# A change to a kernel

A Trainium2 kernel in Tile. Each change is traced through the code before it is run; then its result is given, and at the end why.

## The inputs

From the reference program:

~~~python
D_MODEL = 2048
BATCH = 1
SEQ = 256
DEPTH = 2
N_A = DEPTH // 2
N_B = DEPTH - N_A
N_HEADS = 16
HEAD_DIM = D_MODEL // N_HEADS
CONV_WIDTH = 3
D_FF = 4 * D_MODEL
BLOCK_Q = 128
NORM_EPS = 1e-6
kernel_name = "yoco_shortconv_stickbreaking_sandwich"
_drawn_inputs = setup_inputs
def setup_inputs(seed: int = 0) -> dict:
    key = jax.random.key(seed)
    ks = jax.random.split(key, 16)
    D = D_MODEL
    f32 = jnp.float32
    def nrm(k, shape, fan_in):
        return jax.random.normal(k, shape, f32) * (fan_in ** -0.5)
    def gain(k, shape):
        return 1.0 + 0.02 * jax.random.normal(k, shape, f32)
    return {
        "x": jax.random.normal(ks[0], (BATCH, SEQ, D), f32),
        "a_w_in": nrm(ks[1], (N_A, D, 3 * D), D),
        "a_conv_w": nrm(ks[2], (N_A, CONV_WIDTH, D), CONV_WIDTH),
        "a_w_out": nrm(ks[3], (N_A, D, D), D),
        "kv_norm_g": gain(ks[4], (D,)),
        "w_kv": nrm(ks[5], (D, 2 * D), D),
        "b_w_q": nrm(ks[6], (N_B, D, D), D),
        "b_w_o": nrm(ks[7], (N_B, D, D), D),
        "mix_pre_g": gain(ks[8], (DEPTH, D)),
        "mix_post_g": gain(ks[9], (DEPTH, D)),
        "mlp_pre_g": gain(ks[10], (DEPTH, D)),
        "mlp_post_g": gain(ks[11], (DEPTH, D)),
        "mlp_w_up": nrm(ks[12], (DEPTH, D, D_FF), D),
        "mlp_w_down": nrm(ks[13], (DEPTH, D_FF, D), D_FF),
    }
def setup_inputs(seed=0):
    import zlib
    import numpy as np
    out = dict(_drawn_inputs(seed))
    spreads = {}
    factors = {'kv_norm_g': 17.354, 'mix_post_g': 2.961, 'mlp_pre_g': 3.238, 'mlp_post_g': 3.686}
    for name, (base, spread) in spreads.items():
        noise = np.random.default_rng([zlib.crc32(name.encode()), seed]).standard_normal(out[name].shape)
        drawn = base * np.exp(spread * noise) if base else spread * noise
        out[name] = __import__('jax').numpy.asarray(drawn.astype(out[name].dtype))
    for name, factor in factors.items():
        out[name] = (out[name] * factor).astype(out[name].dtype)
    return out
~~~

## The kernel

This version passes the check below. Parts that the changes do not touch are left out, as marked.

~~~python
import numpy as np
import concourse.bass as bass
import concourse.tile as tile
from concourse import mybir
from concourse._compat import with_exitstack
F32 = mybir.dt.float32
F32R = mybir.dt.float32r
AF = mybir.ActivationFunctionType
ALU = mybir.AluOpType
P = 128
D = 2048
T = 256
NB = T // P
KD = D // P
FF = 4 * D
NH = 16
EPS = 1e-6
LEAD = 6
CH = 8
CW = CH * P
HALF = CW // 2
EDGE = 4
FIRST = 2
QUARTERS = FF // D
PAIRS = KD // 2
SLOTS = {"raw": 6, "rt": 2, "r2": 2, "hi": 6, "lo": 5, "x8": 8, "x4": 8, "c2": 12}
DMA_US = 0.0034
PROD = 0.681
LATER = 14.0
TABLES = {AF.Sqrt: "sqrt_and_others", AF.Exp: "exp_and_others", AF.Ln: "natural_log"}
IN_N = [j * KD + i for i in range(KD) for j in range(3)]
IN_ORDER = [(k, n) for k in range(KD) for n in IN_N[:LEAD]] + [(k, n) for n in IN_N[LEAD:] for k in range(KD)]
G_MIX0, G_KV, G_MIX1, G_C0, G_C1, G_C2, G_MLP0, G_MLP1 = range(8)
NG = 8
B_POST0, B_MPOST0, B_POST1, B_MPOST1 = range(4)
class Buf:
    def __init__(self, cls, shape, dt, name, bank=None):
        self.cls, self.shape, self.dt, self.name, self.bank = cls, shape, dt, name, bank
        self.slot = self.tile = self.home = self.closed = None
        self.writes, self.reads, self.users, self.owner = [], [], [], None
    def col(self, a=0, b=None):
        b = self.shape[1] if b is None else b
        return View(self, [(a, b)], lambda t: t[:, a:b])
    def view(self, spans, ap):
        return View(self, spans, ap)
class View:
    def __init__(self, buf, spans, ap):
        self.buf, self.spans, self.ap = buf, spans, ap
    def w(self):
        return self.ap(self.buf.tile)
    def r(self):
        t = self.ap(self.buf.tile)
        return t.bitcast(F32) if self.buf.dt == F32R else t
    def as3(self, pattern, **sizes):
        return View(self.buf, self.spans, lambda t: self.ap(t).rearrange(pattern, **sizes))
    def bc(self, n):
        return View(self.buf, self.spans, lambda t: self.ap(t).unsqueeze(1).to_broadcast([P, n, self.spans[0][1] - self.spans[0][0]]))
    def on(self, f):
        return View(self.buf, self.spans, lambda t: f(self.ap(t)))
class Task:
    __slots__ = (
        "eng", "dur", "fn", "preds", "succs", "left", "est", "deadline", "allocs", "frees", "start", "end",
        "seq", "kb", "table", "side", "due", "ideal", "begun", "heirs",
    )
class Plan:
    SEM = 0.18
    OVERLAP = {"DVE": 0.08, "ACT": 0.09}
    def __init__(self, slots):
        self.slots = slots
        self.tasks = []
        self.clock = 0.0
        self.banks = [None] * 8
        self.fifo = {c: [] for c in slots}
    def task(self, eng, dur, fn, reads=(), writes=(), side=False, soon=None, kb=0.0, table=None, own=(), after=()):
        t = Task()
        t.eng, t.dur, t.fn, t.seq = eng, dur, fn, len(self.tasks)
        t.begun, t.heirs = set(), []
        t.preds, t.succs, t.allocs, t.kb, t.table, t.side = set(after), [], [], kb, table, side
        t.due = self.clock + soon if soon is not None else None
        t.ideal = self.clock
        t.start = t.end = None
        for v in reads:
            b = v.buf
            for a, z, w in b.writes:
                if any(a < q and p < z for p, q in v.spans):
                    t.preds.add(w)
            if not b.home:
                b.reads += [(p, q, t) for p, q in v.spans]
            b.users.append(t)
        for b in own:
            self._own(b, t)
        for v in writes:
            b = v.buf
            if b.home and b.name == "dump":
                continue
            if b.owner is None:
                self._own(b, t)
            else:
                for p, q in v.spans:
                    for a, z, w in b.writes + b.reads:
                        if a < q and p < z:
                            t.preds.add(w)
            for p, q in v.spans:
                b.writes = [e for e in b.writes if not (p <= e[0] and e[1] <= q)]
                b.reads = [e for e in b.reads if not (p <= e[0] and e[1] <= q)]
                b.writes.append((p, q, t))
            b.users.append(t)
        for v in (*reads, *writes):
            assert not v.buf.closed, v.buf.name
            if v.buf.owner.__class__ is Task:
                t.begun.add(v.buf.owner)
        t.preds.discard(t)
        t.begun -= t.preds
        t.begun.discard(t)
        for p in t.preds:
            p.succs.append(t)
        for p in t.begun:
            p.heirs.append(t)
        self.tasks.append(t)
        if eng == "PE":
            self.clock += dur
        return t
    def _own(self, b, t):
        b.owner = t
        t.allocs.append(b)
        if b.bank is not None:
            old = self.banks[b.bank]
            if old is not None:
                t.preds.update(old.users)
                old.closed = True
            self.banks[b.bank] = b
        elif b.cls is not None:
            self.fifo[b.cls].append(b)
    def place(self):
        tasks, sem = self.tasks, self.SEM
        for t in reversed(tasks):
            d = t.ideal if t.eng == "PE" and not t.side else (t.due if t.due is not None else t.ideal + 25.0)
            for s in t.succs:
                d = min(d, s.deadline - t.dur - sem)
            t.deadline = d
            t.left = len(t.preds) + len(t.begun)
            t.est = 0.0
        free = {c: [(0.0, i) for i in range(n)] for c, n in self.slots.items()}
        live = {}
# ... lines 145 to 147 left out
        turn = {c: 0 for c in self.slots}
        ready = {e: [] for e in ("PE", "DVE", "ACT", "SP", "POOL")}
        main = [t for t in tasks if t.eng == "PE" and not t.side]
        nxt = 0
        avail = {e: 0.0 for e in ready}
# ... lines 153 to 175 left out
        def free_to_go(x):
            lst = ready[x.eng]
            i = len(lst)
            if x.eng == "SP":
                i = 0
                while i < len(lst) and lst[i].deadline <= x.deadline:
                    i += 1
            lst.insert(i, x)
        while done < len(tasks):
# ... lines 185 to 233 left out
            for b in t.allocs:
                if b.bank is None and b.cls is not None:
                    free[b.cls].sort()
                    _, b.slot = free[b.cls].pop(0)
# ... lines 238 to 240 left out
            for x in t.succs:
                x.left -= 1
                lat = sem if x.eng != e or t.kb else 0.0
                if x.eng == "PE" and x.side:
                    lat += 0.35
                x.est = max(x.est, t.end + lat)
# ... lines 247 to 253 left out
            for b in t.frees:
                live[b] -= 1
                last_use[b] = max(last_use.get(b, 0.0), t.end)
                if not live[b] and b.bank is None and b.cls is not None:
                    free[b.cls].append((last_use[b] + sem, b.slot))
                    free[b.cls].sort()
        self.order = sorted(order, key=lambda t: (t.start, t.seq))
        self.span = max(t.end for t in tasks)
    def settle(self):
        for t in self.tasks:
            t.frees = []
        seen = set()
        for t in self.tasks:
            for b in t.allocs:
                if b in seen:
                    continue
                seen.add(b)
                for u in set(b.users):
                    u.frees.append(b)
def seven(stage, i, q, j):
    if stage == "up":
        return UP_SEVEN if (q, j) != (0, 0) else ()
    if stage == "dn":
        return DN_SEVEN if (q, j) != (QUARTERS - 1, 1) else ()
    return ()
UP_SEVEN = (0, 1, 2)
DN_SEVEN = (0, 1, 2, 4)
SUMS_BY_DMA = ()
@with_exitstack
def trunk(ctx, tc, x, xT, vecs, rows, ws, hs, out):
    nc = tc.nc
    ctx.enter_context(tc.manual_schedule(engines=None))
    const = ctx.enter_context(tc.tile_pool(name="const", bufs=1))
    pages = ctx.enter_context(tc.tile_pool(name="pages", bufs=1))
    psum = ctx.enter_context(tc.tile_pool(name="ps", bufs=1, space=bass.MemoryType.PSUM))
    plan = Plan(SLOTS)
    def home(shape, dt, name):
        b = Buf(None, shape, dt, name)
        b.home = True
        b.tile = const.tile(shape, dt, name=name)
        return b
    def page(cls, shape, dt, name):
        return Buf(cls, shape, dt, name)
    def bank(i, name):
        return Buf("ps", [P, 512], F32, name, bank=i)
    gv = home([P, NG, KD], F32, "gv")
    eps = home([P, 1], F32, "eps")
    mean = home([P, P], F32, "mean")
    ones = home([P, P], F32, "ones")
    later = home([P, P], F32, "later")
    causal = home([P, P], F32, "causal")
    ident = home([P, P], F32, "ident")
    later_r = home([P, P], F32R, "later_r")
    ones_r = home([P, P], F32R, "ones_r")
    dump = home([P, 512], F32, "dump")
    stats = home([P, 256], F32, "stats")
    stats.home = False
    stats.owner = True
    used = [0]
    def g(i, k):
        return gv.view([(i * KD + k, i * KD + k + 1)], lambda t: t[:, i, k : k + 1])
    def small(n=1):
        a = used[0]
        used[0] += n
        return stats.col(a, a + n)
    def sub(v, a, b):
        lo = v.spans[0][0]
        return v.buf.col(lo + a, lo + b)
    def width(v):
        return sum(z - a for a, z in v.spans)
    def val(s):
        return s.r() if isinstance(s, View) else s
    def vs(*xs):
        return [x for x in xs if isinstance(x, View)]
    def dve(n, two=True):
        return 0.147 + (0.00105 if two else 0.00055) * n
    def act(out_, in_, func, scale=1.0, bias=0.0, accum=None, **kw):
        n = width(out_)
        dur = 0.155 + 0.000885 * n + (0.13 if isinstance(scale, View) else 0.0) + (0.19 if accum is not None else 0.0)
        def fn():
            more = {"accum_out": accum.w()} if accum is not None else {}
            if bias.__class__ is not float or bias:
                more["bias"] = val(bias)
            nc.scalar.activation(out_.w(), in_.r(), func, scale=val(scale), **more)
        return plan.task(
            "ACT", dur, fn, vs(in_, scale, bias), vs(out_, accum), table=TABLES.get(func), **kw
        )
    def tt(out_, a, b, op, **kw):
        return plan.task(
            "DVE", dve(width(out_)), lambda: nc.vector.tensor_tensor(out_.w(), a.r(), b.r(), op=op),
            [a, b], [out_], **kw
        )
    def stt(out_, a, s, b, op0, op1, **kw):
        return plan.task(
            "DVE", dve(width(out_)) + 0.06,
            lambda: nc.vector.scalar_tensor_tensor(out_.w(), a.r(), val(s), b.r(), op0=op0, op1=op1),
            vs(a, s, b), [out_], **kw
        )
    def ts(out_, a, s0, s1, op0, op1=None, **kw):
        def fn():
            more = {"op1": op1} if op1 is not None else {}
            nc.vector.tensor_scalar(out_.w(), a.r(), val(s0), val(s1), op0=op0, **more)
        return plan.task("DVE", dve(width(out_), False), fn, vs(a, s0, s1), [out_], **kw)
    def copy(out_, a, **kw):
        return plan.task("DVE", dve(width(out_), False), lambda: nc.vector.tensor_copy(out_.w(), a.r()), [a], [out_], **kw)
    def recip(v, **kw):
        return plan.task("DVE", 0.2, lambda: nc.vector.reciprocal(v.w(), v.r()), [v], [v], **kw)
    def load(out_, src, **kw):
        return plan.task("SP", 0.06, lambda: nc.sync.dma_start(out_.w(), src), [], [out_], kb=width(out_) * 0.5, **kw)
    def load_add(out_, src, **kw):
        return plan.task(
            "POOL", 1.2, lambda: nc.gpsimd.dma_start(out_.w(), src, accum_op=ALU.add), [out_], [out_],
            kb=width(out_), **kw
        )
    def store(dst, v, **kw):
        return plan.task("SP", 0.06, lambda: nc.sync.dma_start(dst, v.r()), [v], [], kb=width(v) * 0.5, **kw)
    def mm(out_, lhsT, rhs, dur, start=True, stop=True, side=False, skip=False, **kw):
        return plan.task(
            "PE", dur,
            lambda: nc.tensor.matmul(out_.w(), lhsT.w(), rhs.w(), start=start, stop=stop, skip_group_check=skip),
            [lhsT, rhs] + ([] if start else [out_]), [out_], side=side, **kw
        )
    def transposes(tos, srcs):
        def fn():
            for j, (to, src) in enumerate(zip(tos, srcs)):
                nc.tensor.matmul(
                    to.w(), src.r(), ident.tile[:], is_transpose=True, start=j == 0, stop=True, skip_group_check=True
                )
        return plan.task("PE", 0.109 * len(tos), fn, srcs + [ident.col()], tos, side=True)
    def transposed(to, src):
        transposes([to.col(j * P, (j + 1) * P) for j in range(4)], [sub(src, j * P, (j + 1) * P) for j in range(4)])
    def once(eng, dur, fn, writes, reads=()):
        return plan.task(eng, dur, fn, reads, writes)
    plan.task("ACT", 0.1, lambda: nc.scalar.dma_start(gv.tile[:], vecs.rearrange("p (g k) -> p g k", g=NG)), [], [gv.view([(0, NG * KD)], None)])
    plan.task("ACT", 0.05, lambda: None, table=TABLES[AF.Sqrt])
    once("DVE", 0.1, lambda: nc.vector.memset(eps.tile[:], EPS), [eps.col()])
    once("DVE", 0.2, lambda: nc.vector.memset(mean.tile[:], 1.0 / D), [mean.col()])
    once("DVE", 0.2, lambda: nc.vector.memset(ones.tile[:], 1.0), [ones.col()])
    def selected(b, pattern, op, multiplier):
        once("POOL", 0.5, lambda: nc.gpsimd.affine_select(
            out=b.tile[:], in_=ones.tile[:], pattern=[[pattern, P]], compare_op=op,
            fill=0.0, base=0, channel_multiplier=multiplier,
        ), [b.col()], [ones.col()])
    selected(later, -1, ALU.is_gt, 1)
    selected(causal, 1, ALU.is_gt, -1)
    selected(ident, 1, ALU.is_equal, -1)
    def masks():
        once("DVE", 0.2, lambda: nc.vector.tensor_copy(later_r.tile[:], later.tile[:]), [later_r.col()], [later.col()])
        once("DVE", 0.2, lambda: nc.vector.tensor_copy(ones_r.tile[:], ones.tile[:]), [ones_r.col()], [ones.col()])
    def lower(lo, raw, hi, gain=None):
        if gain is None:
            tt(lo, raw, hi, ALU.subtract)
        else:
            stt(lo, raw, gain, hi, ALU.mult, ALU.subtract)
    def raw_page(name):
        return page("raw", [P, CW], F32, name)
    def split(raw, name, a=0, b=CW, parts=1, gains=None):
        hi, lo = page("hi", [P, CW], F32R, "h" + name), page("lo", [P, CW], F32R, "l" + name)
        n = (b - a) // parts
        for j in range(parts):
            c = (a + j * n, a + (j + 1) * n)
            gain = gains[j] if gains else None
            act(hi.col(*c), raw.col(*c), AF.Copy, scale=1.0 if gain is None else gain)
            lower(lo.col(*c), raw.col(*c), hi.col(*c), gain)
        return hi, lo
    def chunk(w, c, name, parts=1, gains=None):
        raw = raw_page("r" + name)
        n = CW // 2 if parts == 4 else CW
        for a in range(0, CW, n):
            load(raw.col(a, a + n), w[c, :, a : a + n])
        return split(raw, name, parts=parts, gains=gains)
    def operand(name):
        return page("x8", [P, 4, 2, NB, P], F32R, name)
    def at4(k, i, b=0):
        return ((k * 2 + i) * NB + b) * P
    def blk(X, k, i, b):
        o = at4(k % 4, i, b)
        return X[k // 4].view([(o, o + P)], lambda t: t[:, k % 4, i, b, :])
    def both(X, k, i):
        o = at4(k % 4, i)
        return X[k // 4].view([(o, o + NB * P)], lambda t: t[:, k % 4, i, :, :])
    def piece(X, c, i, b):
        return X[c].view([(at4(k, i, b), at4(k, i, b) + P) for k in range(4)], lambda t: t[:, :, i, b, :])
    FORM = {"s2": 0, "s4": 1, "s3": 2, "s1": 3}
    def form(XS, j, i, f):
        o = (i * 4 + FORM[f]) * P
        return XS[j].view([(o, o + P)], lambda t: t[:, i, FORM[f], :])
    def make_forms(XS, pairs, r0, r1, name):
        lo, n = pairs[0] % 2, len(pairs)
        def part(r, k):
            return r.view(
                [((lo + p) * 2 * P + k * P, (lo + p) * 2 * P + (k + 1) * P) for p in range(n)],
                lambda t: t.rearrange("p (q k t) -> p q k t", k=2, t=P)[:, lo : lo + n, k, :],
            )
# ... lines 448 to 452 left out
        for j in pairs:
            XS[j] = page("x4", [P, 2, 4, P], F32R, f"{name}{j}")
            for r, f in ((r0, 0), (r1, 2)):
                src = r.col(j % 2 * 2 * P, (j % 2 + 1) * 2 * P).as3("p (k t) -> p k t", k=2)
# ... lines 457 to 462 left out
    def product(ps, xh, xl, hi, lo, first, last, skip):
        def fn():
            for j, (a, w) in enumerate(((xh, hi), (xh, lo), (xl, hi))):
                nc.tensor.matmul(
                    ps.w(), a.w(), w.w(), start=first and j == 0, stop=last and j == 2, skip_group_check=skip
                )
        plan.task("PE", PROD, fn, [xh, xl, hi, lo] + ([] if first else [ps]), [ps])
    class Group:
        def __init__(self, name, w, base, n, X, banks, evict, ks=1, gains=None, XS=None, sevens=(), seeds=None, qbanks=None, start=None):
            self.name, self.w, self.base, self.n, self.X, self.banks, self.evict = name, w, base, n, X, banks, evict
            self.ks, self.gains, self.XS, self.sevens, self.seeds, self.qbanks = ks, gains, XS, sevens, seeds, qbanks
            self.start = start
            self.ps, self.begun, self.split = {}, set(), {}
        def acc(self, b, c):
            if (b, c) not in self.ps:
                self.ps[b, c] = bank(self.banks[b][c], f"acc{b}{c}")
                if self.seeds is not None:
                    act(self.ps[b, c].col(), self.seeds[b][c], AF.Copy)
                    self.begun.add((b, c))
            return self.ps[b, c]
        def first(self, key):
            if key in self.begun:
                return False
            self.begun.add(key)
            return True
        def parts(self, i):
            if i not in self.split:
                gains = self.gains(i) if self.gains else None
                self.split[i] = chunk(self.w, self.base + i, f"{self.name}{i}", parts=len(gains) if gains else 1, gains=gains)
            return self.split[i]
        def half(self, b, c, i, last):
            hi, lo = self.parts(i)
            ps = self.acc(b, c)
            for k in range(self.ks):
                a = (k if self.ks == 2 else c) * HALF
                kk = i * self.ks + k
                product(
                    ps.col(), blk(self.X, kk, 0, b), blk(self.X, kk, 1, b), hi.col(a, a + HALF), lo.col(a, a + HALF),
                    self.first((b, c)), last and k == self.ks - 1, self.seeds is not None or bool(self.sevens),
                )
        def unit(self, b, i, last=False):
            for c in range(len(self.banks[b])):
                self.half(b, c, i, last)
# ... lines 506 to 533 left out
            def part(z):
                r, h = at[z]
                if r not in done:
                    done[r] = split(r, f"{name}{len(done)}", 0, r.shape[1])
                hi, lo = done[r]
                return hi.col(h * HALF, (h + 1) * HALF), lo.col(h * HALF, (h + 1) * HALF)
            X, k = self.X, 2 * j
            def a(b, q):
                return blk(X, k + q, 0, b), blk(X, k + q, 1, b)
            def s(f):
                return form(self.XS, j, 0, f), form(self.XS, j, 1, f)
            def q(i):
                if i not in self.qs:
                    self.qs[i] = bank(self.qbanks[i], f"q{i}")
                return self.qs[i].col()
            def prod(ps, key, xs, z):
                hi, lo = part(z)
                product(ps, *xs, hi, lo, self.first(key), last, True)
# ... lines 552 to 566 left out
        def mixed(self):
# ... lines 568 to 575 left out
            for j in order:
# ... lines 577 to 580 left out
                else:
                    for k in (2 * j, 2 * j + 1):
                        for b in range(NB):
                            self.unit(b, k, j == ends and k % 2 == 1)
            self.finals()
        def combine(self):
            q = self.qs
            c2 = [page("c2", [P, 512], F32, f"q{z}") for z in range(4)]
            q1, v, v5, w5 = self.sums = [z.col() for z in c2]
            act(q1, q[1].col(), AF.Copy, soon=1.0)
            tt(v, q[6].col(), q1, ALU.subtract, soon=2.0)
            tt(v5, v, q[5].col(), ALU.add, soon=3.0)
            tt(v, v, q[7].col(), ALU.add, soon=4.0)
            tt(w5, v, q[5].col(), ALU.add, soon=5.0)
        def finals(self):
            q1, w, v5, w5 = self.sums
            for (b, c), s, op in (((0, 0), q1, ALU.add), ((1, 0), w, ALU.subtract), ((0, 1), v5, ALU.add), ((1, 1), w5, ALU.add)):
                self.evict(b, c, self.ps.pop((b, c)).col(), s, op)
        def finish(self, b, c):
            self.evict(b, c, self.ps.pop((b, c)).col())
        def whole(self):
            if self.start:
                self.start()
            if self.sevens:
                self.mixed()
                return
            for i in range(self.n):
                for b in range(NB):
                    self.unit(b, i, i == self.n - 1)
            for b, c in self.order_out():
                self.finish(b, c)
        def order_out(self):
            return [(b, c) for c in range(len(self.banks[0])) for b in range(NB)]
# ... lines 614 to 629 left out
        return order
    def run(groups, enter=False, leave=False):
        units = [(gr, i) for gr in groups for i in range(gr.n)] if (enter or leave) else []
        if not units:
            for gr in groups:
                gr.whole()
            return
        first, last = EDGE if enter else 0, len(units) - (EDGE if leave else 0)
        for b in range(NB):
            for gr, i in units[:first]:
                gr.unit(b, i)
        for gr, i in units[first:last]:
            if i == 0 and gr.start is not None:
                gr.start()
            for b in range(NB):
                gr.unit(b, i, i == gr.n - 1)
            if i == gr.n - 1:
                for b, c in gr.order_out():
                    gr.finish(b, c)
        if leave:
            gr = groups[-1]
            for c in range(2):
                for i in range(gr.n - EDGE, gr.n):
                    gr.half(0, c, i, i == gr.n - 1)
                gr.finish(0, c)
            for i in range(gr.n - EDGE, gr.n):
                gr.unit(1, i, i == gr.n - 1)
            for c in range(2):
                gr.finish(1, c)
    def rows512(ap, b, c):
        return ap[b * P : (b + 1) * P, c * 512 : (c + 1) * 512]
    class Norms:
        def __init__(self, name, post, src, dst, gain=None, tbanks=(0, 1), sevens=(), last=False, then=None):
            self.name, self.src, self.dst, self.gain, self.tbanks, self.sevens, self.last = name, src, dst, gain, tbanks, sevens, last
            self.post_row, self.turn, self.then = post, 0, then
            self.ss = [small(4) for _ in range(NB)]
            self.bias = [small() for _ in range(NB)]
            self.r = [small() for _ in range(NB)]
            self.sq = [small(4) for _ in range(NB)]
            self.hs = [small() for _ in range(NB)]
            self.mg = [[None] * 4 for _ in range(NB)]
            self.X, self.XS, self.raw, self.tr = [None] * 4, {}, {}, {}
            self.h = None
        def prepare(self):
            self.gpost = [page("x4", [P, CW], F32, "gpost") for _ in range(2)]
            for z, t in enumerate(self.gpost):
                load(t.col(), rows[self.post_row][:, z * CW : (z + 1) * CW])
            self.h = [[page("x4", [P, CW], F32, f"hh{b}{z}") for z in range(2)] for b in range(NB)]
            for b in range(NB):
                for z, t in enumerate(self.h[b]):
                    load(t.col(), self.src[b * P : (b + 1) * P, z * CW : (z + 1) * CW])
        def cols(self, t, c):
            return t[c // 2].col(c % 2 * 512, (c % 2 + 1) * 512)
        def post(self, b, c, ps, scale=None):
            mg = self.mg[b][c] = page("c2", [P, 512], F32, "mg")
            act(dump.col(), ps, AF.Square, scale=1.0 if scale is None else scale, accum=sub(self.ss[b], c, c + 1), soon=1.0)
            gp = self.cols(self.gpost, c)
            if scale is None:
                tt(mg.col(), ps, gp, ALU.mult, soon=1.0)
            else:
                stt(mg.col(), ps, scale, gp, ALU.mult, ALU.mult, soon=1.0)
            if c == 2:
                t, s = self.bias[b], self.ss[b]
                tt(t, sub(s, 0, 1), sub(s, 1, 2), ALU.add)
                tt(t, t, sub(s, 2, 3), ALU.add)
                ts(t, t, 1.0 / D, EPS, ALU.mult, ALU.add)
            if c == 3:
                self.finish(b)
        def finish(self, b):
            r = self.r[b]
            act(r, sub(self.ss[b], 3, 4), AF.Sqrt, bias=self.bias[b], scale=1.0 / D)
            recip(r)
            for c in range(4):
                h = self.cols(self.h[b], c)
                stt(h, self.mg[b][c].col(), r, h, ALU.mult, ALU.add, soon=2.0 + c)
                if self.last:
                    store(rows512(self.dst, b, c), h, soon=3.0 + c)
                else:
                    self.enter(b, c, h)
            if not self.last:
                for z, t in enumerate(self.h[b]):
                    store(self.dst[b * P : (b + 1) * P, z * CW : (z + 1) * CW], t.col(), soon=25.0)
                self.squares(b)
                if b == NB - 1:
                    for c in sorted({j // 2 for j in self.sevens}):
                        make_forms(self.XS, [j for j in self.sevens if j // 2 == c], self.raw[0, c], self.raw[1, c], "us")
        def enter(self, b, c, h):
            if self.X[c] is None:
                self.X[c] = operand(f"u{c}")
            if any(j // 2 == c for j in self.sevens):
                self.raw[b, c] = page("c2", [P, 512], F32, "uraw")
            def new():
                self.turn += 1
                return bank(self.tbanks[(self.turn - 1) % (len(self.tbanks) if b else 2)], "tr")
            def turned(k, src, bs):
                wide = len(bs) == NB
                hi, lw = [both(self.X, k, i) if wide else blk(self.X, k, i, bs[0]) for i in range(2)]
                src = src.as3("p (b t) -> p b t", b=NB) if wide else src
                gain = g(self.gain, k)
                act(hi, src, AF.Copy, scale=gain)
                stt(lw, src, gain, hi, ALU.mult, ALU.subtract)
            def raw(k, src, b):
                if (b, c) in self.raw and k // 2 in self.sevens:
                    act(self.raw[b, c].col(k % 4 * P, (k % 4 + 1) * P), src, AF.Copy, scale=g(self.gain, k), soon=20.0)
            ks = range(4 * c, 4 * c + 4)
            if c == 0 or self.gain is None:
                ps = new()
                transposes([ps.col(j * P, (j + 1) * P) for j in range(4)], [sub(h, j * P, (j + 1) * P) for j in range(4)])
                if self.gain is None:
                    src = ps.col().as3("p (k t) -> p k t", k=4)
# ... lines 740 to 752 left out
            for z in range(2):
                transposes(
                    [pss[z].col((m * NB + e) * P, (m * NB + e + 1) * P) for m in range(2) for e in range(NB)],
                    [sub((self.wait[c], h)[e], (2 * z + m) * P, (2 * z + m + 1) * P) for m in range(2) for e in range(NB)],
                )
                for m in range(2):
# ... lines 759 to 763 left out
        def squares(self, b):
            s = self.sq[b]
            for c in range(4):
                act(dump.col(), self.cols(self.h[b], c), AF.Square, accum=sub(s, c, c + 1), soon=25.0)
            tt(sub(s, 0, 2), sub(s, 0, 2), sub(s, 2, 4), ALU.add)
            tt(sub(s, 0, 1), sub(s, 0, 1), sub(s, 1, 2), ALU.add)
            r = self.hs[b]
            if self.gain is None:
                act(r, sub(s, 0, 1), AF.Sqrt, bias=eps.col(), scale=1.0 / D)
                recip(r)
            else:
                ts(r, sub(s, 0, 1), 1.0 / D, EPS, ALU.mult, ALU.add)
                recip(r)
    def convolution():
        rot = {"i": -1}
        def next_bank(name):
            rot["i"] += 1
            return bank(rot["i"] % 8, name)
        stores = [page("x4", [P, CW], F32, f"tmp{z}") for z in range(5)]
        def ring(places):
            at = {"i": -1}
            def take():
                at["i"] += 1
                return places[at["i"] % len(places)]
            return take
        quarter = [stores[z].col(q * T, (q + 1) * T) for z in range(4) for q in range(4)]
        vplaces = [stores[4].col(z * (T + 2), (z + 1) * (T + 2)) for z in range(2)]
        sums, halves, convs, vring = ring(quarter[:8]), ring(quarter[8:11]), ring(quarter[11:13]), ring(vplaces)
        rstd, rstd2 = quarter[13], quarter[14]
        u = [operand(f"u{c}") for c in range(4)]
        acc = page("c2", [P, 2 * T], F32, "sumsq")
        xpair, wsplit = {}, {}
        w = ws["in"]
        def load_x(q):
            if q < KD // 2:
                xpair[q] = page("c2", [P, 2 * T], F32, "x")
                load(xpair[q].col(), xT[:, q * 2 * T : (q + 1) * 2 * T])
        at_tile = {kn: i for i, kn in enumerate(IN_ORDER)}
        def mms(tiles):
            for part in range(2):
                for ps, k, n in tiles:
# ... lines 805 to 812 left out
                    if part == 0:
                        mm(ps.col(), wv, xs, 0.231, start=k == 0, stop=False)
                    else:
                        mm(ps.col(0, T), wv, xh, 0.12, start=False, stop=k == KD - 1)
        def combined(ps):
            b = halves()
            act(b, ps.view([(0, 2 * T)], lambda t: t[:, T : 2 * T]), AF.Copy, soon=2.0)
            s = sums()
            tt(s, ps.col(0, T), b, ALU.add, soon=3.0)
            return s
        def enter(k):
            xp, gain = xpair[k // 2].col(k % 2 * T, (k % 2 + 1) * T).as3("p (b t) -> p b t", b=NB), g(G_MIX0, k)
            act(both(u, k, 0), xp, AF.Copy, scale=gain)
            stt(both(u, k, 1), xp, gain, both(u, k, 0), ALU.mult, ALU.subtract)
            if k % 2:
                if k == 1:
                    act(acc.col(), xpair[0].col(), AF.Square, soon=20.0)
                else:
                    sq = page("c2", [P, 2 * T], F32, "sq")
                    act(sq.col(), xpair[k // 2].col(), AF.Square, soon=20.0)
                    tt(acc.col(), acc.col(), sq.col(), ALU.add, soon=25.0)
        y = [None] * 4
        state = {"scale": False}
        def statistics():
            tt(acc.col(0, T), acc.col(0, T), acc.col(T, 2 * T), ALU.add)
            ps = bank(LEAD - 1, "ms")
            mm(ps.col(0, T), mean.col(), acc.col(0, T), 0.44)
            act(rstd, ps.col(0, T), AF.Sqrt, bias=eps.col())
            recip(rstd)
            tt(rstd2, rstd, rstd, ALU.mult)
            state["scale"] = True
        for o in (0, T + 2):
            v = stores[4].col(o, o + 2)
            plan.task("DVE", 0.1, lambda v=v: nc.vector.memset(v.w(), 0.0), [], [v])
        def conv_tile(i, sx, sc, sb):
            tt(sx, sx, sc, ALU.mult)
            v = vring()
            tt(sub(v, 2, T + 2), sx, rstd2, ALU.mult)
            c = convs()
            act(c, sub(v, 2, T + 2), AF.Copy, scale=g(G_C2, i))
            stt(c, sub(v, 1, T + 1), g(G_C1, i), c, ALU.mult, ALU.add)
            stt(c, sub(v, 0, T), g(G_C0, i), c, ALU.mult, ALU.add)
            tt(sb, sb, rstd, ALU.mult)
            tt(sb, sb, c, ALU.mult)
            if y[i // 4] is None:
                y[i // 4] = operand("y4")
            src = sb.as3("p (b t) -> p b t", b=NB)
            act(both(y, i, 0), src, AF.Copy)
            tt(both(y, i, 1), src, both(y, i, 0), ALU.subtract)
# ... lines 862 to 875 left out
        for i in range(LEAD // 3, KD):
            new = []
            for j in range(3):
                ps = next_bank("acc")
                for k in range(0, KD, CH):
                    mms([(ps, k + m, IN_N[3 * i + j]) for m in range(CH)])
                if not state["scale"]:
                    statistics()
                new.append(combined(ps))
# ... lines 885 to 890 left out
    SETS = ([[0, 1], [2, 3]], [[4, 5], [6, 7]])
    def qset(s):
        (a, b), (c, d) = SETS[s]
        return {5: a, 7: b, 1: c, 6: d}
    side = {"set": 1}
    def next_set():
        s = side["set"]
        side["set"] = 1 - s
        return SETS[s], qset(1 - s)
    def mlp(i, before, after):
        part = [[[None] * 2 for _ in range(NB)] for _ in range(2)]
        for q in range(QUARTERS):
            hid, hidS, raws = [None] * 4, {}, {}
            dn_sevens = sorted({p for j in range(2) for p in seven("dn", i, q, j)})
            def up_evict(j, banks):
                def evict(b, c, ps, add=None, op=None):
                    n = 2 * j + c
                    if add is None:
                        st = page("c2", [P, 512], F32, "relu")
                        act(st.col(), ps, AF.Relu, soon=1.5)
                        st = st.col()
# ... lines 912 to 933 left out
            for j in range(2):
                banks, qb = next_set()
                gr = Group(
                    f"u{i}{q}{j}", ws[f"up{i}{q}"], j * KD, KD, before.X, banks, up_evict(j, banks),
                    XS=before.XS, sevens=seven("up", i, q, j), qbanks=qb,
                )
                run([gr], enter=(q, j) == (0, 0))
            def down_evict(j):
                def evict(b, c, ps, add=None, op=None):
# ... lines 943 to 945 left out
                    if part[j][b][c] is None:
                        part[j][b][c] = page("c2", [P, 512], F32, "part")
                    to = part[j][b][c].col()
                    if add is None:
# ... lines 950 to 955 left out
            for j in range(2):
                banks, qb = next_set()
                seeds = None if q == 0 else [[part[j][b][c].col() for c in range(2)] for b in range(NB)]
                gr = Group(
                    f"d{i}{q}{j}", ws[f"dn{i}{q}"], j * KD, KD, hid, banks, down_evict(j),
                    XS=hidS, sevens=seven("dn", i, q, j), seeds=seeds, qbanks=qb,
# ... lines 962 to 965 left out
                if q == QUARTERS - 1 and j == 0:
                    after.prepare()
                run([gr], leave=leave)
    def sublayer(norms, j):
        return lambda b, c, ps: norms.post(b, 2 * j + c, ps)
    mix0 = Norms("mix0", B_POST0, x, hs, gain=G_MLP0, sevens=UP_SEVEN)
    kv = Norms("kv", B_MPOST0, hs, hs)
    mix1 = Norms("mix1", B_POST1, hs, hs, gain=G_MLP1, sevens=UP_SEVEN)
    end = Norms("end", B_MPOST1, hs, out, last=True)
    def two_groups(name, w, X, norms):
        grs = []
        for j in range(2):
            banks, _ = next_set()
            grs.append(Group(f"{name}{j}", w, j * KD, KD, X, banks, sublayer(norms, j)))
        norms.tbanks = [banks[b][c] for b in range(NB) for c in range(2)]
        return grs
    outs = two_groups("o", ws["out"], y, mix0)
    outs[0].start = mix0.prepare
    run(outs, leave=True)
    mlp(0, mix0, kv)
    W3 = T + P
    v = [[None] * 4 for _ in range(NB)]
    o = [None] * 4
    logs, gone, rq = {}, {}, []
    rot = {"z": 0, "other": 0}
    def abank(name):
        kind = "z" if name == "z" else "other"
        rot[kind] += 1
        return bank((4 if kind == "z" else 6) + rot[kind] % 2, name)
    A = {}
    chain = [None]
    def tabled(t):
        if chain[0] is not None and chain[0] not in t.preds:
            t.preds.add(chain[0])
            chain[0].succs.append(t)
        chain[0] = t
        return t
    def to_attention():
        masks()
        A["k"] = [page("x4", [P, CW], F32, "kT") for _ in range(2)]
        A["q"] = page("x4", [P, CW], F32, "qT")
        A["l"] = [page("x4", [P, CW], F32, "lb") for _ in range(3)] + [page("c2", [P, 512], F32, "lb") for _ in range(2)]
        A["g"] = page("x8", [P, D], F32R, "gone")
        A["t"], A["m"] = [page("c2", [P, 512], F32, z) for z in ("tk", "lm")]
        for b in range(NB):
            r = small()
            ts(r, kv.hs[b], float(P) ** -0.5, None, ALU.mult)
            rq.append(r)
    def kview(hd, a, b):
        return A["k"][(hd // 4) % 2].col(hd % 4 * T + a, hd % 4 * T + b)
    def qview(hd, a, b):
        return A["q"].col(hd % 4 * T + a, hd % 4 * T + b)
    def lb(hd):
        i = hd % 8
        return A["l"][i // 2].col(i % 2 * W3, (i % 2 + 1) * W3) if i < 6 else A["l"][i - 3].col(0, W3)
    def diagonal(v_):
        lo = v_.spans[0][0]
        return v_.buf.view(
            [(lo, lo + P), (lo + 2 * P, lo + 3 * P)],
            lambda t: t[:, lo : lo + W3].rearrange("p (a b) -> p a b", b=P)[:, 0:3:2, :],
        )
    cc = causal.view([(0, P)], lambda t: t[:].unsqueeze(1).to_broadcast([P, 2, P]))
    def scores(hd):
        z = bank(4 + hd % 2, "z")
        def fn():
            nc.tensor.matmul(z.tile[:, :T], kview(hd, 0, P).w(), qview(hd, 0, T).w(), start=True, stop=True)
            nc.tensor.matmul(z.tile[:, T:W3], kview(hd, P, T).w(), qview(hd, P, T).w(), start=True, stop=True)
        plan.task("PE", 0.68, fn, [kview(hd, 0, T), qview(hd, 0, T)], [z.col(0, W3)], side=True)
        e = lb(hd)
        act(e, z.col(0, W3), AF.Abs, soon=LATER + 2.0)
        tabled(act(e, e, AF.Exp, scale=-1.0, soon=LATER + 3.0))
        logs[hd] = z, e
    def log_sigmoids(hds):
        for hd in hds:
            z, e = logs[hd]
            zz = z.col(0, W3)
            tabled(act(e, e, AF.Ln, bias=1.0, soon=LATER + 4.0))
            stt(e, zz, 0.0, e, ALU.min, ALU.subtract, soon=LATER + 5.0)
            lm = A["m"].col(0, W3)
# ... lines 1045 to 1048 left out
            gone[hd] = first, second
            for part, src, n in ((first, sub(lm, 0, T), T), (second, sub(lm, T, W3), P)):
                act(sub(part, 0, n), src, AF.Copy, soon=LATER + 8.0)
                tt(sub(part, n, 2 * n), src, sub(part, 0, n), ALU.subtract, soon=LATER + 9.0)
    def weights(hd):
        e, (first, second) = logs[hd][1], gone.pop(hd)
        ex, ey = abank("ex"), abank("ey")
        def fn():
            nc.tensor.matmul(ex.tile[:], later_r.tile[:], first.w(), start=True, stop=False)
            nc.tensor.matmul(
                ex.tile[:].rearrange("p (a t) -> p a t", a=2)[:, :, P:], ones_r.tile[:],
                second.w().rearrange("p (a t) -> p a t", a=2), start=False, stop=True,
            )
            nc.tensor.matmul(ey.tile[:, :T], later_r.tile[:], second.w(), start=True, stop=True)
        plan.task("PE", 0.5, fn, [first, second, later_r.col(), ones_r.col()], [ex.col(), ey.col(0, T)], side=True)
        for a in range(2):
            tt(sub(e, 0, T), sub(e, 0, T), ex.col(a * T, (a + 1) * T), ALU.add, soon=LATER + 2.0)
            tt(sub(e, T, W3), sub(e, T, W3), ey.col(a * P, (a + 1) * P), ALU.add, soon=LATER + 3.0)
        tabled(act(e, e, AF.Exp, soon=LATER + 4.0))
        tt(diagonal(e), diagonal(e), cc, ALU.mult, soon=LATER + 5.0)
    def mixed(hd, at=None):
        a = logs.pop(hd)[1]
        ot = abank("o") if at is None else bank(at, "o")
        vv = [v[b][hd // 4].col(hd % 4 * P, (hd % 4 + 1) * P) for b in range(NB)]
        def fn():
            nc.tensor.matmul(ot.tile[:, :T], vv[0].w(), sub(a, 0, T).w(), start=True, stop=False)
            nc.tensor.matmul(ot.tile[:, P:T], vv[1].w(), sub(a, T, W3).w(), start=False, stop=True)
# ... lines 1076 to 1079 left out
        act(both(o, hd, 0), src, AF.Copy, soon=LATER + 2.0)
        tt(both(o, hd, 1), src, both(o, hd, 0), ALU.subtract, soon=LATER + 3.0)
    def keep_v(b, c, ps):
        v[b][c] = page("c2", [P, 512], F32, "v")
        if b == 0 or c < 2:
            act(v[b][c].col(), ps, AF.Copy, scale=kv.hs[b], soon=2.0)
        else:
            ts(v[b][c].col(), ps, kv.hs[b], None, ALU.mult, soon=2.0)
    def heads_of(j, kind, scale, then=None):
        def evict(b, c, ps):
            t = A["t"].col()
            act(t, ps, AF.Copy, scale=scale(b), soon=1.0)
            tr = abank("tr")
            transposed(tr, t)
            to = (A["k"][j % 2] if kind == "k" else A["q"]).view(
                [(m * T + b * P, m * T + (b + 1) * P) for m in range(4)],
                lambda s: s[:, :].rearrange("p (k t) -> p k t", k=4)[:, :, b * P : (b + 1) * P],
            )
            copy(to, tr.col().as3("p (k t) -> p k t", k=4), soon=2.5)
            if b == 1 and then:
                then()
        return evict
    def slots(j):
        def pair(p):
            return (2 * p, 2 * p + 1)
# ... lines 1105 to 1120 left out
    def k_gains(i, tiles):
        return lambda c: [g(i, (c * tiles + m) % KD) for m in range(tiles)]
    def values(j):
        banks = [[0, 1], [2, 3]] if j else [[4, 5], [6, 7]]
        return Group(f"v{j}", ws[f"v{j}"], 0, KD, kv.X, banks, lambda b, c, ps: keep_v(b, 2 * j + c, ps), gains=k_gains(G_KV, 1))
    groups = [values(0)]
    for j in range(4):
        for i, (kind, scale) in enumerate((("k", lambda b: kv.hs[b]), ("q", lambda b: rq[b]))):
# ... lines 1129 to 1137 left out
    def keep_v1(b, c, ps):
        keep_v(b, 2 + c, ps)
        if (b, c) == (1, 1):
            for n, hd in enumerate(A["rest"]):
                mixed(hd, 4 + n % 4)
# ... lines 1143 to 1151 left out
    def tile_of(b):
        if b.tile is None:
            if b.bank is not None:
                b.tile = psum.tile(b.shape, b.dt, tag=f"b{b.bank}", name=b.name)
            else:
                b.tile = pages.tile(b.shape, b.dt, tag=f"{b.cls}{b.slot}", name=b.name)
# ... lines 1158 to 1164 left out
def columns(v):
    return v.reshape(KD, P).T
def tiled(w, order):
    k, n = w.shape
    t = w.reshape(k // P, P, n // P, P).transpose(0, 2, 1, 3)
    ks, ns = zip(*order)
    t = t[list(ks), list(ns)]
    return np.ascontiguousarray(
        t.reshape(len(order) // CH, CH, P, P).transpose(0, 2, 1, 3).reshape(len(order) // CH, P, CW)
    )
def banded(w, cols=CW, sevens=None):
    k, n = w.shape
    m = CW // cols
    t = w.reshape(k // (P * m), m, P, n // cols, cols).transpose(3, 0, 2, 1, 4)
    t = np.ascontiguousarray(t.reshape(-1, P, CW))
    for gi, pairs in enumerate(sevens or ()):
        for j in pairs:
            a = gi * (k // P) + 2 * j
            c0, c1 = t[a].copy(), t[a + 1].copy()
            t[a] = np.concatenate([c0[:, :HALF], c1[:, HALF:]], axis=1)
            t[a + 1] = np.concatenate([c1[:, :HALF], c0[:, HALF:]], axis=1)
    return t
def kernel(**inputs):
# ... lines 1188 to 1219 left out
    ap = {
        k: nc.dram_tensor(k, v.shape, _mybir.dt.from_np(v.dtype), kind="ExternalInput").ap()
        for k, v in arrays.items()
    }
    hs = nc.dram_tensor("hs", (T, D), _mybir.dt.float32, kind="Internal").ap()
    out = nc.dram_tensor("out", (T, D), _mybir.dt.float32, kind="ExternalOutput").ap()
# ... lines 1226 to 1232 left out
~~~

## The check

Each version is built for the chip and then run in the instruction-level simulator with its race detector on. The run must end, and the outputs must be finite and agree with the reference within bounds. A version can fail by a data race, a semaphore race, a deadlock, NaN or inf, wrong values, a read of memory that it has not written, or a refusal by the build. The simulator fills memory that was never written with NaN and refuses most reads of bytes that still belong to an earlier tile. Tile gives a tile its slot at its first write; tiles of one tag take their slots in the order in which the code first writes them, while other ready work may be reordered; a deadlock over slots is found when the kernel is built.

## Change 1, to the kernel above

~~~diff
--- before.py
+++ after.py
@@ -84,6 +84,8 @@
             for a, z, w in b.writes:
                 if any(a < q and p < z for p, q in v.spans):
                     t.preds.add(w)
+            if b.bank is not None:
+                t.preds.update(w for a, z, w in b.reads if w.eng != eng and any(a < q and p < z for p, q in v.spans))
             if not b.home:
                 b.reads += [(p, q, t) for p, q in v.spans]
             b.users.append(t)
@@ -298,24 +300,21 @@
         return Buf("ps", [P, 512], F32, name, bank=i)
     gv = home([P, NG, KD], F32, "gv")
     eps = home([P, 1], F32, "eps")
-    mean = home([P, P], F32, "mean")
     ones = home([P, P], F32, "ones")
-    later = home([P, P], F32, "later")
+    later = page("c2", [P, P], F32, "later")
     causal = home([P, P], F32, "causal")
     ident = home([P, P], F32, "ident")
     later_r = home([P, P], F32R, "later_r")
     ones_r = home([P, P], F32R, "ones_r")
     dump = home([P, 512], F32, "dump")
-    stats = home([P, 256], F32, "stats")
-    stats.home = False
-    stats.owner = True
-    used = [0]
     def g(i, k):
         return gv.view([(i * KD + k, i * KD + k + 1)], lambda t: t[:, i, k : k + 1])
+    used = [0]
     def small(n=1):
-        a = used[0]
-        used[0] += n
-        return stats.col(a, a + n)
+        used[0] += 1
+        b = home([P, n], F32, f"stat{used[0]}")
+        b.home, b.owner = False, True
+        return b.col()
     def sub(v, a, b):
         lo = v.spans[0][0]
         return v.buf.col(lo + a, lo + b)
@@ -387,7 +386,6 @@
     plan.task("ACT", 0.1, lambda: nc.scalar.dma_start(gv.tile[:], vecs.rearrange("p (g k) -> p g k", g=NG)), [], [gv.view([(0, NG * KD)], None)])
     plan.task("ACT", 0.05, lambda: None, table=TABLES[AF.Sqrt])
     once("DVE", 0.1, lambda: nc.vector.memset(eps.tile[:], EPS), [eps.col()])
-    once("DVE", 0.2, lambda: nc.vector.memset(mean.tile[:], 1.0 / D), [mean.col()])
     once("DVE", 0.2, lambda: nc.vector.memset(ones.tile[:], 1.0), [ones.col()])
     def selected(b, pattern, op, multiplier):
         once("POOL", 0.5, lambda: nc.gpsimd.affine_select(
@@ -400,6 +398,7 @@
     def masks():
         once("DVE", 0.2, lambda: nc.vector.tensor_copy(later_r.tile[:], later.tile[:]), [later_r.col()], [later.col()])
         once("DVE", 0.2, lambda: nc.vector.tensor_copy(ones_r.tile[:], ones.tile[:]), [ones_r.col()], [ones.col()])
+    masks()
     def lower(lo, raw, hi, gain=None):
         if gain is None:
             tt(lo, raw, hi, ALU.subtract)
@@ -648,21 +647,18 @@
                     gr.finish(b, c)
         if leave:
             gr = groups[-1]
-            for c in range(2):
-                for i in range(gr.n - EDGE, gr.n):
-                    gr.half(0, c, i, i == gr.n - 1)
-                gr.finish(0, c)
-            for i in range(gr.n - EDGE, gr.n):
-                gr.unit(1, i, i == gr.n - 1)
-            for c in range(2):
-                gr.finish(1, c)
+            for b in range(NB):
+                for c in range(2):
+                    for i in range(gr.n - EDGE, gr.n):
+                        gr.half(b, c, i, i == gr.n - 1)
+                    gr.finish(b, c)
     def rows512(ap, b, c):
         return ap[b * P : (b + 1) * P, c * 512 : (c + 1) * 512]
     class Norms:
         def __init__(self, name, post, src, dst, gain=None, tbanks=(0, 1), sevens=(), last=False, then=None):
             self.name, self.src, self.dst, self.gain, self.tbanks, self.sevens, self.last = name, src, dst, gain, tbanks, sevens, last
             self.post_row, self.turn, self.then = post, 0, then
-            self.ss = [small(4) for _ in range(NB)]
+            self.ss = [[small() for _ in range(4)] for _ in range(NB)]
             self.bias = [small() for _ in range(NB)]
             self.r = [small() for _ in range(NB)]
             self.sq = [small(4) for _ in range(NB)]
@@ -682,7 +678,7 @@
             return t[c // 2].col(c % 2 * 512, (c % 2 + 1) * 512)
         def post(self, b, c, ps, scale=None):
             mg = self.mg[b][c] = page("c2", [P, 512], F32, "mg")
-            act(dump.col(), ps, AF.Square, scale=1.0 if scale is None else scale, accum=sub(self.ss[b], c, c + 1), soon=1.0)
+            act(dump.col(), ps, AF.Square, scale=1.0 if scale is None else scale, accum=self.ss[b][c], soon=1.0)
             gp = self.cols(self.gpost, c)
             if scale is None:
                 tt(mg.col(), ps, gp, ALU.mult, soon=1.0)
@@ -690,14 +686,14 @@
                 stt(mg.col(), ps, scale, gp, ALU.mult, ALU.mult, soon=1.0)
             if c == 2:
                 t, s = self.bias[b], self.ss[b]
-                tt(t, sub(s, 0, 1), sub(s, 1, 2), ALU.add)
-                tt(t, t, sub(s, 2, 3), ALU.add)
+                tt(t, s[0], s[1], ALU.add)
+                tt(t, t, s[2], ALU.add)
                 ts(t, t, 1.0 / D, EPS, ALU.mult, ALU.add)
             if c == 3:
                 self.finish(b)
         def finish(self, b):
             r = self.r[b]
-            act(r, sub(self.ss[b], 3, 4), AF.Sqrt, bias=self.bias[b], scale=1.0 / D)
+            act(r, self.ss[b][3], AF.Sqrt, bias=self.bias[b], scale=1.0 / D)
             recip(r)
             for c in range(4):
                 h = self.cols(self.h[b], c)
@@ -836,8 +832,8 @@
         def statistics():
             tt(acc.col(0, T), acc.col(0, T), acc.col(T, 2 * T), ALU.add)
             ps = bank(LEAD - 1, "ms")
-            mm(ps.col(0, T), mean.col(), acc.col(0, T), 0.44)
-            act(rstd, ps.col(0, T), AF.Sqrt, bias=eps.col())
+            mm(ps.col(0, T), ones.col(), acc.col(0, T), 0.44)
+            act(rstd, ps.col(0, T), AF.Sqrt, bias=eps.col(), scale=1.0 / D)
             recip(rstd)
             tt(rstd2, rstd, rstd, ALU.mult)
             state["scale"] = True
@@ -1001,7 +997,6 @@
         chain[0] = t
         return t
     def to_attention():
-        masks()
         A["k"] = [page("x4", [P, CW], F32, "kT") for _ in range(2)]
         A["q"] = page("x4", [P, CW], F32, "qT")
         A["l"] = [page("x4", [P, CW], F32, "lb") for _ in range(3)] + [page("c2", [P, 512], F32, "lb") for _ in range(2)]
~~~

### Trace

1. Hunks in order.
 - `task`: a read of a banked buffer gains preds on earlier overlapping reads by another engine.
 - Homes: `mean` goes, `later` becomes a `c2` page of [128,128], and the one `stats` tile becomes one home tile per `small` call.
 - Prologue: the `mean` memset goes, and `masks()` runs right after the three `selected` calls.
 - `run(leave=True)`: row block 1 is now done column by column, over the last four chunks.
 - `Norms.ss`: four separate [P,1] tiles per block; `post` and `finish` follow.
 - `statistics`: `ones` replaces `mean`, with `scale=1.0 / D`.
 - `to_attention`: `masks()` goes.

2. New preds. Can they close a cycle or miss a variable? The comprehension walks `b.reads`, which holds (p, q, task) triples from tasks created earlier. For `post`, the Square on ACT reads bank columns 0..512, then the `tt`/`stt` on DVE reads the same span, so the DVE task now follows ACT. A task with two views of one bank sees itself with the same `eng`, and `w.eng != eng` excludes it. `preds` are joined to `succs` only afterwards, so `left`, counted from `preds` and `begun`, matches. `t.begun -= t.preds` keeps an owner from counting twice. All edges run from a lower to a higher `seq`, and `tabled` also adds only an earlier task. No cycle arises. Two readers of one bank × quadrant on ACT and DVE collide per the Trainium skill's PSUM page, and the edge forbids an overlap in the plan.

3. Does the extra edge starve slot allocation? Within a class, `fifo` and `turn` suggest creation order; the test in `place` is left out. Under that order, the earliest unplaced task in creation order has every pred placed, and the live pages of its class come only from earlier tasks. A stall would therefore likely need creation order itself to exceed the slot count. The edge changes no `own`, no `allocs` and no last reader in that order, so the count per class is the same as before at that hunk.

4. `later` as a page. `page` is defined above the line. `selected(later, -1, ...)` evaluates `b.tile[:]` inside the lambda, at emission; its write `[b.col()]` meets `owner is None`, so `_own` records it in `allocs` and in `fifo["c2"]` as the first entry. `tile_of` gives it `pages.tile(..., tag="c2<slot>")`. Who reads it? Only `masks`, through `later_r.tile[:], later.tile[:]`, with `[later.col()]` declared as a read. `settle` puts the buffer in `frees` of both the POOL writer and the DVE copy, and the slot is returned at `last_use[b] + sem`. The next `c2` tile of that slot is emitted after the copy. Had `masks` stayed in `to_attention`, the page would have been held until then in creation order; the diff removes that call.

5. Size of that page: 512 B in a class whose other pages are 512 × 4 = 2048 B. Tags share slots sized to the largest tile, so a small first tile does not shrink the slot. The tags `c20`..`c211` do not clash with `x4*`, `x8*`, `r2*` or `rt*`. The POOL operand lies in SBUF, which is legal for `affine_select`. The DVE copy writes F32R from F32 with the same instruction as before.

6. Are the mask inputs ready that early? `ones` is memset by a DVE task declared before `selected`; `later_r` depends on the select and `ones_r` on the memset. Both are homes of their own, so nothing reuses their bytes before `weights`. `causal` and `ident` are unaltered. In creation order `later` is dead before the first `xpair` or `acc` page is owned, so `c2` peaks of 12 are not raised.

7. `small`. First trip: `used[0]` becomes 1 and `home([P, 4], F32, ...)` or `home([P, 1], ...)` returns a tile named `stat1`. Could distinct homes share one slot of the `bufs=1` pool? All the other homes already come through the same `const.tile(shape, dt, name=name)` line and stay live together, so names separate them; `stat{n}` is unique. `b.home = False, owner = True` makes reads tracked and skips `_own`, and `owner.__class__ is Task` is false, so `begun` gains nothing.

8. Indices. `self.sq[b]` is a 4-wide tile, and `sub(s, 2, 4)` has `lo` = 0, giving columns 2..4. `self.ss[b][c]` is a view of 0..1. At c=2 the bias sums `s[0]`, `s[1]`, `s[2]`; each was written as `accum` at c=0,1,2. At c=3 `finish` reads `self.ss[b][3]`, just written. `hs`, `r` and `bias` are written before they are read. No printed line still applies `sub` to `ss`.

9. Space. `small` calls: per `Norms` 8 + 2 + 2 + 2 + 2 = 16, times four instances = 64, plus two in `to_attention` = 66. At 32 B padding each that is 2112 B per partition. Removed: `stats` 1024, `mean` 512, `later` 512 = 2048 B. Growth is 64 B. The known page classes sum to 192512 B (raw 24576, hi 24576, lo 20480, x8 65536, x4 32768, c2 24576). The sizes of `rt` and `r2` are on omitted lines, so the total cannot be formed; 64 B is small.

10. `statistics`. Ones times the sum of squares gives the column sum on every partition; the ACTIVATE computes sqrt(sum/2048 + eps), equal to the old sqrt(mean + eps). `ones` is F32 [128,128] in SBUF, a legal stationary operand paired with F32 `acc`. `eps` stays memset. `mean` has no remaining printed user.

11. `run(leave)`, with n=16 and EDGE=4: chunks 12..15. b=0: c=0 over 12,13,14,15 and finish, then c=1 and finish. b=1: now the same, where earlier c=0 and c=1 alternated. Each accumulator (1,c) still gets k=12..15 in order, with `last` true only at i=15, and `first` false since earlier chunks began it. Are the chunks alive? `parts(i)` caches them at b=0; four `hi` and four `lo` are held against 6 and 5 slots, as b=0 always required. No new chunk is split in the b=1 pass.

12. Does finishing (1,0) before the (1,1) products break a bank? `finish(1,0)` calls `post` with column 2, which allocates `mg` and sums `bias`; transposes start only at c=3, in `finish(b)`. For b=0 the transposes take `tbanks[:2]`, which in `two_groups` are block 0's banks, already evicted, while block 1 accumulates in the other two. The (1,1) products write a different bank than the one ACT and DVE read for (1,0). In creation order `mg` for (1,0) and then (1,1) sees the same live `c2` pages as before, because products own none. The `tbanks` set for the MLP norms are on omitted lines; their use is not altered by this hunk.

13. Weighing. No fault was found. The riskiest new access is the DVE read of the short-lived `later` page, whose `c2` slot then goes to another page; it is closed by the declared `[later.col()]` read and `free[b.cls].append((last_use[b] + sem, b.slot))`. The residual risk is the unseen space total and the hidden placement lines. The version is expected to build, run and agree with the reference.

Verdict before the run: it passes the check (chance of passing: 88 in 100).

### Result

The version passed the check.

## Why change 1 passed

A near version deadlocked:

~~~text
DeadlockException: Deadlock detected!
Tile stat_77 (needed by I-3000, InstActivation from kernel.py::333) is waiting for a slot of tag 'stat' (without tag= or offset=, a tile's tag is its name) of pool 'const' (bufs=1); all of that tag's slots are held by stat_76.
Tile ro110_3034 (needed by I-3035, InstDMACopy from kernel.py::358) is waiting for a slot of tag 'raw1' of pool 'pages' (bufs=1); all of that tag's slots are held by ro14_2905.
If the tiles on a line above must be live at the same time, raise bufs= for their tag or give some of them another tag.
  line 1219, in kernel: with _tile.TileContext(nc) as tc:
~~~

From that version to this one (the hunks that bear on the fault; 6 others are left out):

~~~diff
--- before.py
+++ after.py
@@ -309,6 +310,8 @@
     def g(i, k):
         return gv.view([(i * KD + k, i * KD + k + 1)], lambda t: t[:, i, k : k + 1])
+    used = [0]
     def small(n=1):
-        b = home([P, n], F32, "stat")
+        used[0] += 1
+        b = home([P, n], F32, f"stat{used[0]}")
         b.home, b.owner = False, True
         return b.col()
~~~

The riskiest edit splits one `stats` tile into 66 small ones, all made by a single line in `small`. Pool `const` has `bufs=1`, and `home` passes only `name=name`. By the message, a tile's tag is then its name, and each tag has one slot.

`post` writes the four statistics of a row block into separate tiles. The first two are both read by the first add of the bias sum at `c == 2`, so they must be live together. `f"stat{used[0]}"` gives every tile its own name, hence its own tag and slot.

The near version used the constant `"stat"`. Its run says that stat_77, needed by an InstActivation, waits for the slot of tag 'stat', which stat_76 holds. Likely this is an accumulator write in `post`, blocked by a sibling whose reader comes later in the code. The line for 'raw1' is likely a knock-on: a weight load waits for a page whose users stand behind that activation. Tile found the cycle while building, so there was no program.

The other edits also hold. `masks()` runs early, so the `c2` page `later` dies at once. The 1/D factor moves into `scale=1.0 / D`. The new bank edges only run forward.

On a chip. No chip run of this version is shown, and a pass in the simulator leaves that open.

The trace in hindsight. The forecast was right. Step 7 decided it: it asked whether distinct homes share one slot of the `bufs=1` pool and closed that with the unique `stat{n}`. Step 13 ranked the `later` page as riskiest, a matter of weighing.

The recount agrees: 16 calls per `Norms`, 64 for four, 66 in all, 2112 B against 2048 B removed, growth 64 B, and 192512 B for the printed page classes. 

Step 3 rested on the left-out placement test in `place`, and step 9 on the unseen `rt` and `r2` shapes. The pass settles both doubts for build and simulator: the slots do not stall and the space suffices.

To carry over. When one tile is split into several made by a shared helper in a `bufs=1` pool, check that each tile that must live beside the others gets its own name or tag, or raise `bufs=` for their tag, since without `tag=` or `offset=` the name is the tag.
